# A change to a kernel

A Trainium2 kernel in raw Bass. Each change is traced through the code before it is run; then its result is given, and at the end why.

## The inputs

From the reference program:

~~~python
D_MODEL = 1024
BATCH = 1
SEQ = 512
DEPTH = 2
D_MIX = D_MODEL
D_LRU = D_MIX // 2
H_LRU = 8
LRU_BLK = D_LRU // H_LRU
CONV_W = 4
LRU_C = 8.0
D_NSA = D_MIX - D_LRU
HEAD_DIM = 64
N_HEADS = D_NSA // HEAD_DIM
N_KV = 2
GROUP = N_HEADS // N_KV
KV_W = N_KV * HEAD_DIM
CMP_LEN = 32
CMP_STRIDE = 16
CMP_HID = 256
SLC_BLK = 64
SLC_TOPK = 16
WINDOW = 512
WIN_QBLK = 128
SLC_QBLK = 64
ROPE_THETA = 10000.0
EPS = 1e-6
NEG = -1e30
FORCE_BONUS = 1e4
SCALE = HEAD_DIM ** -0.5
D_IN = 2 * D_LRU + 2 * D_NSA + 6 * KV_W + 3 * N_HEADS
kernel_name = 'hymba_griffin_nsa_hybrid'
F32 = jnp.float32
_drawn_inputs = setup_inputs
def setup_inputs(seed: int = 0) -> dict:
    key = jax.random.key(seed)
    ks = jax.random.split(key, 20)
    nrm = lambda k, shape, scale: jax.random.normal(k, shape, dtype=F32) * scale
    u = jax.random.uniform(ks[7], (DEPTH, D_LRU), dtype=F32, minval=0.9, maxval=0.999)
    a0 = u ** (1.0 / LRU_C)
    return {
        'x': nrm(ks[0], (BATCH, SEQ, D_MODEL), 1.0),
        'norm_g': 1.0 + nrm(ks[1], (DEPTH, D_MODEL), 0.02),
        'w_in': nrm(ks[2], (DEPTH, D_MODEL, D_IN), D_MODEL ** -0.5),
        'conv_w': nrm(ks[3], (DEPTH, CONV_W, D_LRU), CONV_W ** -0.5),
        'conv_b': nrm(ks[4], (DEPTH, D_LRU), 0.02),
        'lru_wa': nrm(ks[5], (DEPTH, H_LRU, LRU_BLK, LRU_BLK), LRU_BLK ** -0.5),
        'lru_ba': nrm(ks[6], (DEPTH, D_LRU), 0.02),
        'lru_wi': nrm(ks[8], (DEPTH, H_LRU, LRU_BLK, LRU_BLK), LRU_BLK ** -0.5),
        'lru_bi': nrm(ks[9], (DEPTH, D_LRU), 0.02),
        'lru_lambda': jnp.log(a0) - jnp.log1p(-a0),
        'cmp_pos_k': nrm(ks[10], (DEPTH, CMP_LEN, HEAD_DIM), 0.1),
        'cmp_pos_v': nrm(ks[11], (DEPTH, CMP_LEN, HEAD_DIM), 0.1),
        'cmp_k_w1': nrm(ks[12], (DEPTH, CMP_LEN * HEAD_DIM, CMP_HID), (CMP_LEN * HEAD_DIM) ** -0.5),
        'cmp_k_w2': nrm(ks[13], (DEPTH, CMP_HID, HEAD_DIM), CMP_HID ** -0.5),
        'cmp_v_w1': nrm(ks[14], (DEPTH, CMP_LEN * HEAD_DIM, CMP_HID), (CMP_LEN * HEAD_DIM) ** -0.5),
        'cmp_v_w2': nrm(ks[15], (DEPTH, CMP_HID, HEAD_DIM), CMP_HID ** -0.5),
        'w_out': nrm(ks[16], (DEPTH, D_MIX, D_MODEL), D_MIX ** -0.5),
        'final_g': 1.0 + nrm(ks[17], (D_MODEL,), 0.02),
    }
def setup_inputs(seed=0):
    import zlib
    import numpy as np
    out = dict(_drawn_inputs(seed))
    spreads = {}
    factors = {'norm_g': 4.944,
     'lru_ba': 8.0,
     'lru_bi': 8.0,
     'cmp_pos_k': 8.0,
     'cmp_pos_v': 3.366,
     'final_g': 2.875}
    for name, (base, spread) in spreads.items():
        noise = np.random.default_rng([zlib.crc32(name.encode()), seed]).standard_normal(out[name].shape)
        drawn = base * np.exp(spread * noise) if base else spread * noise
        out[name] = __import__('jax').numpy.asarray(drawn.astype(out[name].dtype))
    for name, factor in factors.items():
        out[name] = (out[name] * factor).astype(out[name].dtype)
    return out
~~~

## The kernel

This version passes the check below. Parts that the changes do not touch are left out, as marked.

~~~python
from contextlib import ExitStack
import numpy as np
import concourse.bass as bass
from concourse import mybir
F32, F32R, BF16 = mybir.dt.float32, mybir.dt.float32r, mybir.dt.bfloat16
ALU, ACT, AX = mybir.AluOpType, mybir.ActivationFunctionType, mybir.AxisListType
P = 128
D_MODEL, SEQ, DEPTH = 1024, 512, 2
D_LRU = D_NSA = 512
LRU_BLK, CONV_W = 64, 4
HD, N_KV, GROUP = 64, 2, 4
CMP_LEN, CMP_STRIDE, CMP_HID = 32, 16, 256
EPS, BIG = 1e-6, 1e30
KT = D_MODEL // P
TT = SEQ // P
CT = D_LRU // P
NC = SEQ // CMP_STRIDE - CMP_LEN // CMP_STRIDE + 1
NPAIR = CMP_LEN // 2
NBLK = N_KV * NC
NCOL = NBLK + 2
HT = CMP_HID // P
COL_U, COL_GL, COL_Q, COL_GN = 0, 512, 1024, 1536
COL_KC, COL_VC, COL_KS, COL_VS, COL_KW, COL_VW, COL_GATE = 2048, 2176, 2304, 2432, 2560, 2688, 2816
N_GATE, GATE_COLS = 24, 32
PG, PFG, PCW, PCB, PBA, PBI, PLAM, NPAR = 0, 16, 24, 56, 64, 72, 80, 88
N_STAGE, N_RING, N_PT, N_E, N_SWP = 4, 3, 3, 6, 2
N_PAIR_COL = 2 * P
FIRST_PIECES = (5, 6)
ROUND_PIECES = ((3,) * 4 + (2,) * 14 + (1,) * 6, (4,) * 4 + (3,) * 12 + (2,) * 8)
SECOND_PIECES, ROUND_AHEAD, TILE_GAP = 2, 2, 12
X_AHEAD, X_ON_ACT, N_WARM = 3, (3, 5, 7), 20
FIRST, SECOND, LAST = "kc", "vc", "vw"
GROUPS = [(0, 0), (0, 1), (0, 2), (1, 2), (1, 0), (1, 1), (2, 0), (2, 2), (2, 1), (3, 2), (3, 0), (3, 1)]
def group_order(i):
    return [group for group in GROUPS if group[0] == i]
def group_end(key):
    if key[0] == "C":
        return (key[1], 2) if key[2] == 1 else None
    return key[1:3] if key[3:] == (1, key[1]) else None
def probs_before(i, b, pair):
    if i == 0:
        return []
    if i == 1 or (i, b) == (2, 0):
        return [(i - 1, 0, pair), (i - 1, 1, pair)]
    return [(i, 0, pair)] if b else [(i - 1, 1, pair)]
def score_steps():
    steps = []
    for i in range(TT):
        heads = [(pair, r) for pair in range(2) for r in range(2)]
        if i < 2:
            n = 2 - i
            steps += [(i, (0, 1), tuple(heads[at:at + n])) for at in range(0, 4, n)]
        else:
            steps += [(i, (b,), (head,)) for b in range(2) for head in heads]
    return steps
def parts(step):
    return [(b, *head) for head in step[2] for b in step[1]]
def exp_parts(step, n):
    if len(step[1]) == 1:
        return [(0, n)]
    return [(at, g) for at, part in enumerate(parts(step)) if part[0] == n for g in range(N_KV)]
def tile_rounds():
    rounds = []
    for i, b in GROUPS:
        if b == 2:
            rounds.append([("C", i, pair) for pair in range(2)])
        elif i == 0:
            rounds += [] if b else [[("P", i, 0, pair, 0), ("P", i, 1, pair, 0)] for pair in range(2)]
        elif i == 1:
            rounds += [] if b else [[("P", i, c, pair, k) for k in range(2)] for pair in range(2) for c in range(2)]
        else:
            tiles = [("P", i, b, pair, k) for pair in range(2) for k in range(i + 1)]
            rounds += [tiles[at:at + 2] for at in range(0, len(tiles), 2)]
    return rounds
def attention(l):
# ... lines 76 to 80 left out
    taken = 0
    def fill(n):
        nonlocal taken
        out = []
# ... lines 85 to 97 left out
        def put(st):
            nonlocal silus
            out.append(st)
            if st[0] == "SG":
                silus += 1
        def finish(n, i):
            due.setdefault(n, []).append(("Y", l, i))
            due.setdefault(n + 2, []).append(("YH", l, "n", i))
            due.setdefault(n + 5, []).append(("YL", l, "n", i))
# ... lines 107 to 144 left out
    turned = {key[1:4]: n for n, tiles in enumerate(rounds) for key in tiles if key[0] == "P"}
    def score(n):
        if not ahead:
            return []
        if any(turned[unit] > n for b, pair, _ in parts(ahead[0]) for unit in probs_before(ahead[0][0], b, pair)):
            return []
        return [ahead.pop(0)]
    def exps(step):
        return [("EX", l, step, n) for n in range(2)]
    ahead.pop(0)
    second = ahead.pop(0)
    s = [*fill(2), ("TURN", l, LAST), ("TURNE", l, LAST), *fill(FIRST_PIECES[l] - 2), ("S", l, second), ("MX", l, second, 0),
         ("MX", l, second, 1), *fill(SECOND_PIECES), *exps(second), ("CS2", l)]
    late, needed, due_coefs, owed = [], [], [], []
    for n, tiles in enumerate(rounds):
        woven_in = fill(ROUND_PIECES[l][n])
        if tiles[0][1:4] in needed:
            s += late + woven_in[:ROUND_AHEAD] + [("T", l, tiles[0]), ("T", l, tiles[1])] + woven_in[ROUND_AHEAD:]
# ... lines 163 to 167 left out
        due_coefs += [key[1:3] for key in tiles if key[0] == "P" and key[3:] == (1 if key[1] else 0, 0)]
# ... lines 169 to 174 left out
        s += [("W", l, tile) for tile in tiles]
    return put_later(s + fill(len(pieces)))
def schedule():
    s = []
    for l in range(DEPTH):
        def z(name, early=()):
            if early:
                s.extend([("ZP", l, name, 0, KT // 2), *((st[0], l, *st[1:]) for st in early), ("ZP", l, name, KT // 2, KT)])
            else:
                s.append(("ZP", l, name, 0, KT))
            s.extend([("Z", l, name), ("HI", l)])
        def c1(kv, *parts):
            s.extend(("C1", l, kv, part) for part in parts)
        def add(*steps):
            s.extend((st[0], l, *st[1:]) for st in steps)
# ... lines 190 to 260 left out
def stem(name):
    return name.rstrip("0123")
def ends_chunk(st):
    return st[0] in ("Z", "ON") or (st[0] == "F" and st[2] == KT - 1)
def chunk_of(st):
    return st[1] if st[0] == "F" else st
class Plan:
    def __init__(self, sched):
# ... lines 269 to 309 left out
        for at, st in enumerate(sched):
            if ends_chunk(st):
                for later in sched[at + 1:]:
                    if ends_chunk(later):
                        break
                    if later[0] == "C1":
                        self.loads.append(later)
                self.loads += self.split[n:n + 1]
                n += 1
# ... lines 319 to 339 left out
        self.turn_no = {key: n for n, key in enumerate(self.turns)}
        self.data = [key for key in self.turns if key[1] != "B"]
        self.data_no = {key: n for n, key in enumerate(self.data)}
        self.groups = [st[1:] for st in sched if st[0] == "O"]
        self.group_no = {key: n for n, key in enumerate(self.groups)}
        self.coefs = [st[1:] for st in sched if st[0] == "K"]
        self.coef_no = {key: n for n, key in enumerate(self.coefs)}
        self.silus = {key: n for n, key in enumerate(st[1:] for st in sched if st[0] == "SG")}
        self.staged_at, count = {}, [0] * N_STAGE
        for n, key in enumerate(self.loads):
            count[n % N_STAGE] += 16 * self.pieces(key)
            self.staged_at[key] = count[n % N_STAGE]
    @staticmethod
    def pieces(key):
        if key[0] in ("ON", "OT"):
            return 2
        return 2 if key[0] == "Z" and stem(key[2]) in ("q", "gn") else 1
    @staticmethod
    def z_keys(key):
        return [key] if key[0] == "Z" else [(key[0], key[1], 2 * key[2] + mm) for mm in range(2)]
    @staticmethod
    def use(uses, key, who, banks):
        def last(bank):
            return max((n for n, u in enumerate(uses) if u[2] == bank), default=-1)
        bank = min(range(banks), key=last)
        uses.append((key, who, bank, last(bank)))
    def freed(self, uses, n):
        who = uses[n][1]
        return who, sum(u[1] == who for u in uses[:n + 1])
def hybrid_trunk(nc, x, norm_g, w_in, conv_w, conv_b, lru_wa, lru_ba, lru_wi, lru_bi, lru_lambda,
                 cmp_pos_k, cmp_pos_v, cmp_k_w1, cmp_k_w2, cmp_v_w1, cmp_v_w2, w_out, final_g,
                 rope_cos, rope_sin, out):
    sched = schedule()
    plan = Plan(sched)
    split_no, load_no, z_no, aux_no, e_no = plan.split_no, plan.load_no, plan.z_no, plan.aux_no, plan.e_no
    rope_no, step_no, turn_no, data_no, group_no = plan.rope_no, plan.step_no, plan.turn_no, plan.data_no, plan.group_no
    ctx = ExitStack()
    with ctx:
        def sb(name, shape, dt=F32):
            return ctx.enter_context(nc.sbuf_tensor(name, shape, dt))
        def sem(name):
            return ctx.enter_context(nc.semaphore(name))
        def psum(name, n):
            return [ctx.enter_context(nc.psum_tensor(f"{name}{k}", [P, SEQ], F32)) for k in range(n)]
        xT = sb("xT", [P, KT, SEQ])
        h_hi, h_lo = sb("h_hi", [P, KT, SEQ], F32R), sb("h_lo", [P, KT, SEQ], F32R)
        y_hi, y_lo = sb("y_hi", [P, CT, SEQ], F32R), sb("y_lo", [P, CT, SEQ], F32R)
        stage = sb("stage", [P, N_STAGE, KT * P])
        w_hi, w_lo = sb("w_hi", [P, N_RING, KT * P], F32R), sb("w_lo", [P, N_RING, KT * P], F32R)
        probs = sb("probs", [P, 8, SEQ])
        probsT = sb("probsT", [P, N_PT + 1, SEQ])
        q_st = sb("q_st", [P, 8, SEQ], F32R)
        k_st = sb("k_st", [P, 2, 2, SEQ], F32R)
        v_sb = sb("v_sb", [P, 2, TT, P])
        silu_g = sb("silu_g", [P, 4, SEQ])
        cosT, sinT = sb("cosT", [P, SEQ]), sb("sinT", [P, SEQ])
        ident, ones = sb("ident", [P, P]), sb("ones", [P, P])
        ident_b, causal_b = sb("ident_b", [P, 2, P], BF16), sb("causal_b", [P, 2, P], BF16)
        E = sb("E", [P, N_E, SEQ])
        swp = sb("swp", [P, N_SWP, SEQ])
        rstd, pick = sb("rstd", [P, SEQ]), sb("pick", [P, N_GATE])
        gate_w = sb("gate_w", [P, KT, GATE_COLS])
        upad = sb("upad", [P, SEQ + CONV_W - 1])
        cmpb = sb("cmpb", [P, NPAIR * NCOL])
        w_gates = sb("w_gates", [P, CT, 2 * LRU_BLK])
        w2 = sb("w2", [P, 2, HT, HD])
        par, posT = sb("par", [P, NPAR]), sb("posT", [P, 2, DEPTH, NPAIR])
        hb, hid = sb("hb", [P, HT, NCOL]), sb("hid", [P, HT, NBLK])
        halves, fold = sb("halves", [P, CMP_HID]), sb("fold", [P, NCOL])
        kc_bd, vc_sb = sb("kc_bd", [P, N_KV * NC]), sb("vc_sb", [NC, N_KV, HD])
        mask_c, row_ok = sb("mask_c", [P, TT, NC]), sb("row_ok", [P, TT])
        gates = sb("gates", [P, TT, N_GATE])
        mn, rs, coef = sb("mn", [P, 2, N_KV, 4]), sb("rs", [P, 2, 2, 8]), sb("coef", [P, 8])
        mnc, rsc = sb("mnc", [P, TT, 8]), sb("rsc", [P, TT, 8])
        soft = sb("soft", [P, 5, 8])
        nsp, psp = sb("nsp", [P, 8]), sb("psp", [P, 8])
        hba, hbi = sb("hba", [P, 8]), sb("hbi", [P, 8])
        ms, mhalf, rt = sb("ms", [P, TT]), sb("mhalf", [P, TT]), sb("rt", [P, TT])
        x_sq, table = sb("x_sq", [P, TT]), sb("table", [P, 1])
        par_row, pos_row = E[:, 0, 0:P], E[:, 0, P:2 * P]
        flat = cmpb[:, :].rearrange("p (j c) -> p j c", c=NCOL)
        sc = cmpb[:, 0:TT * 8 * NC].rearrange("p (i h c) -> p i h c", i=TT, c=NC)
        fin_sq, fin_ms, fin_rt = sb("fin_sq", [P, TT, 2]), sb("fin_ms", [P, TT]), sb("fin_rt", [P, TT])
        x_tok = probs[:, :, :].rearrange("p (t a) n -> p t (a n)", t=TT)
        dump = [E[:, 2:4, :], E[:, 4:6, :], silu_g[:, 0:2, :], silu_g[:, 2:4, :]]
        sq_tmp, sq_acc, spread_c = swp[:, 0, :], upad[:, CONV_W - 1:], upad[:, CONV_W - 1:]
        diag = probs[:, 0, :]
        UC, A = [probs[:, 0, :], probs[:, 1, :]], [probs[:, 2, :], probs[:, 3, :]]
        M, IU = [probs[:, 4, :], probs[:, 5, :]], [probs[:, 6, :], probs[:, 7, :]]
        THR, THI, TH, SQ = (probsT[:, n, :] for n in range(4))
        wide_c = probsT[:, N_PT, :]
        yn_hi, yn_lo = q_st[:, 0:GROUP, :], q_st[:, GROUP:2 * GROUP, :]
        z_ps, s_ps, t_ps = psum("z_ps", 2), psum("s_ps", 2), psum("t_ps", 2)
        (o_ps,), (a_ps,) = psum("o_ps", 1), psum("a_ps", 1)
        x_banks = [*t_ps, s_ps[0]]
        o_banks, z_banks, aux_banks = [o_ps, a_ps], [*z_ps, o_ps], [a_ps, s_ps[1]]
        x_in = [sem(f"x_in{c}") for c in range(TT)]
        norm_in, par_in, tab_in, small_in = sem("norm_in"), sem("par_in"), sem("tab_in"), sem("small_in")
        x_turned, x_copied, x_copied_act, x_squared, x_mean = sem("x_turned"), sem("x_copied"), sem("x_copied_act"), sem("x_squared"), sem("x_mean")
        staged = [sem(f"staged{k}") for k in range(N_STAGE)]
        stored = sem("stored")
        hi_split, lo_dve, cmp_used = sem("hi_split"), sem("lo_dve"), sem("cmp_used")
        z_full, z_dve = sem("z_full"), sem("z_dve")
        gates_full, gates_read = sem("gates_full"), sem("gates_read")
        a_full, a_dve, a_act = sem("a_full"), sem("a_dve"), sem("a_act")
        s_full, t_full = sem("s_full"), sem("t_full")
        dve_link, pool_link = sem("dve_link"), sem("pool_link")
        first_consts = sem("first_consts")
        consts, lam_ok, exp_lam, lru_par = sem("consts"), sem("lam_ok"), sem("exp_lam"), sem("lru_par")
        x_new, h_hi_ok, h_lo_ok = sem("x_new"), sem("h_hi_ok"), sem("h_lo_ok")
        squared, sq_added, root_ok, diag_ok = sem("squared"), sem("sq_added"), sem("root_ok"), sem("diag_ok")
        gate_tanh, silu_ok = sem("gate_tanh"), sem("silu_ok")
        conv_ok, a_ok, th_ok, sq_ok, m_ok, root_m = sem("conv_ok"), sem("a_ok"), sem("th_ok"), sem("sq_ok"), sem("m_ok"), sem("root_m")
        ylru_ok, ylru_hi, ylru_lo = sem("ylru_ok"), sem("ylru_hi"), sem("ylru_lo")
        flat_ok, flat_act, hid_in, hid_tanh, hid_ok = sem("flat_ok"), sem("flat_act"), sem("hid_in"), sem("hid_tanh"), sem("hid_ok")
# ... lines 455 to 463 left out
        N_CONST = 7
        def wait_x(eng, m):
            on_act = sum(k in X_ON_ACT for k in range(m + 1))
            if m in X_ON_ACT:
                eng.wait_ge(x_copied_act, on_act)
            else:
                eng.wait_ge(x_copied, m + 1 - on_act)
        def wait_z(eng, key):
            before = plan.z[z_no[key]][3]
            if before >= 0:
                who, count = plan.freed(plan.z, before)
                eng.wait_ge(z_free[who], count)
        def wait_aux(eng, key):
            before = plan.aux[aux_no[key]][3]
            if before >= 0:
                who, count = plan.freed(plan.aux, before)
                eng.wait_ge(a_free[who], count)
        def z_bank(key):
            return z_banks[plan.z[z_no[key]][2]]
        def aux_bank(key):
            return aux_banks[plan.aux[aux_no[key]][2]]
        def e_slot(key):
            return E[:, e_no[key] % N_E, :]
        def stage_of(key):
            return stage[:, load_no[key] % N_STAGE, :]
        def gate_part(key):
            return stage_of(key)[:, 0:KT * GATE_COLS].rearrange("p (k n) -> p k n", k=KT)
        def hi_count(n):
            return sum(key[2] != "gate" for key in plan.split[:n + 1])
        def split_into(n):
            key, slot = plan.split[n], n % N_RING
            if key[0] == "OT":
                return [h[:, 2 * key[2]:2 * key[2] + 2, :].rearrange("p a n -> p (a n)") for h in (h_hi, h_lo)]
            return [w_hi[:, slot, :], w_lo[:, slot, :]]
        def fin_half(t, c):
            return xT[:, c * CT:(c + 1) * CT, t * P:(t + 1) * P]
        def out_half(t, c):
            return out[0][t * P:(t + 1) * P, c * SEQ:(c + 1) * SEQ].rearrange("p (m j) -> p m j", j=P)
        def per_layer(things, l):
            return len(things) // DEPTH * l
        def wait_low(eng, n):
            eng.wait_ge(lo_dve, n + 1)
        def prob_cols(i, b):
            return b * (i + 1) * P if i < 2 else 0
        def wait_turned(eng, key):
            d = data_no[key]
            eng.wait_ge(pt_dve if d % 2 else pt_act, d // 2 + 1)
        def wait_turn_bank(eng, n):
            if n >= 2:
                old = plan.turns[n - 2]
                if old[1] == "B":
                    eng.wait_ge(spread_ok, plan.coef_no[(old[0], old[2], old[3])] + 1)
                else:
                    wait_turned(eng, old)
        def o_bank(l, i, b):
            return o_banks[group_no[(l, i, b)] % 2]
# ... lines 520 to 535 left out
        def x_part(eng, c):
            cols = slice(c * 2 * P, (c + 1) * 2 * P)
            eng.dma_start(x_tok[:, :, cols], x[0].rearrange("(t p) n -> p t n", p=P)[:, :, cols]).then_inc(x_in[c], 16)
        def chunk_done(n):
            return z_no[plan.z_keys(plan.split[n])[-1]] + 1
# ... lines 541 to 599 left out
                else:
                    sync.wait_ge(gates_full, 2 * CT * l)
                    sync.wait_ge(a_dve, plan.freed(plan.aux, aux_no[("HID", l - 1, 1)])[1])
                for ab, w in enumerate((lru_wa, lru_wi)):
                    for h in range(2):
                        at = (ab ^ h) * LRU_BLK
                        sync.dma_start(w_gates[h * HD:(h + 1) * HD, :, at:at + LRU_BLK],
                                       w[l].rearrange("(t h) i j -> h i t j", h=2)[h]).then_inc(small_in, 16)
                for kv, w in enumerate((cmp_k_w2, cmp_v_w2)):
                    sync.dma_start(w2[:, kv, :, :], w[l].rearrange("(m p) d -> p m d", p=P)).then_inc(small_in, 16)
            x_part(sync, 0)
            load(0)
            x_part(sync, 2)
            load(1)
            load(2)
            for at, src in ((PFG, final_g.rearrange("(m p) -> m p", p=P)),
                            (PCW, conv_w.rearrange("l j (t p) -> (l j t) p", p=P)),
                            (PCB, conv_b.rearrange("l (t p) -> (l t) p", p=P)),
                            (PBA, lru_ba.rearrange("l (t p) -> (l t) p", p=P)),
                            (PLAM, lru_lambda.rearrange("l (t p) -> (l t) p", p=P))):
                sync.dma_start(par_row[at:at + src.shape[0], :], src).then_inc(par_in, 16)
            for h in range(2):
                sync.dma_start(par_row[PBI:PLAM, (1 - h) * LRU_BLK:(2 - h) * LRU_BLK],
                              lru_bi.rearrange("l (t h i) -> h (l t) i", t=CT, h=2)[h]).then_inc(par_in, 16)
            for kv, pos in enumerate((cmp_pos_k, cmp_pos_v)):
                n = DEPTH * NPAIR
                sync.dma_start(pos_row[kv * n:(kv + 1) * n, :],
                               pos.rearrange("l (j h) d -> (l j) (h d)", h=2)).then_inc(par_in, 16)
            load(3)
            sync.dma_start(cosT[:, :], rope_cos).then_inc(tab_in, 16)
            for a in range(4):
                sync.dma_start(sinT[32 * a:32 * a + 32, :], rope_sin[32 * (a ^ 1):32 * (a ^ 1) + 32, :]).then_inc(tab_in, 16)
            small_weights(0)
            for n in range(N_STAGE, len(plan.loads)):
                load(n)
                if plan.loads[n][0] == "OL" and plan.loads[n][2] == 0 and plan.loads[n][1] + 1 < DEPTH:
                    small_weights(plan.loads[n][1] + 1)
            sync.wait_ge(rot_ok, len(plan.rope))
            for c, tab in enumerate((cosT, sinT)):
                sync.dma_start(tab[:, :], final_g[c * SEQ:(c + 1) * SEQ].partition_broadcast(P)).then_inc(fin_g, 16)
            for t in range(TT):
                for c, done in enumerate((fin_act, fin_dve)):
                    if t < TT - 1 or c == 1:
                        sync.wait_ge(done, t + 1)
                        sync.dma_start(out_half(t, c), fin_half(t, c)).then_inc(stored, 16)
            sync.wait_ge(stored, 16 * 2 * TT)
        @block.gpsimd
        def _(pool):
            links = [0]
            def link(ins):
                links[0] += 1
                ins.then_inc(pool_link, 1)
                pool.wait_ge(pool_link, links[0])
            link(pool.memset(ident[:, :], 0.0))
            link(pool.affine_select(out=ident[:, :], in_=ident[:, :], compare_op=ALU.not_equal, fill=1.0,
                                    base=0, pattern=[[-1, P]], channel_multiplier=1))
            pool.memset(ones[:, :], 1.0).then_inc(first_consts, 1)
            link(pool.memset(ident_b[:, :, :], 0.0))
            for h in range(2):
                rows = slice(h * HD, (h + 1) * HD)
                link(pool.affine_select(out=ident_b[rows, :, :], in_=ident_b[rows, :, :], compare_op=ALU.not_equal, fill=1.0, base=0,
                                        pattern=[[HD, 2], [-1, P]], channel_multiplier=1))
            gate_rows = ident[:, :].rearrange("p (j n) -> p j n", n=GATE_COLS)[:, :, GATE_COLS - N_GATE:GATE_COLS]
            link(pool.tensor_tensor(pick[:, :], gate_rows[:, 0, :], gate_rows[:, 1, :], ALU.add))
            link(pool.tensor_tensor(pick[:, :], pick[:, :], gate_rows[:, 2, :], ALU.add))
            pool.tensor_tensor(pick[:, :], pick[:, :], gate_rows[:, 3, :], ALU.add).then_inc(consts, 1)
            pool.tensor_tensor(fold[:, :], ident[:, 0:NCOL], ident[:, NCOL:2 * NCOL], ALU.add).then_inc(consts, 1)
            link(pool.memset(causal_b[:, :, :], 0.0))
            for h in range(2):
                rows = slice(h * HD, (h + 1) * HD)
                link(pool.affine_select(out=causal_b[rows, :, :], in_=causal_b[rows, :, :], compare_op=ALU.is_ge, fill=BIG, base=0,
                                        pattern=[[HD, 2], [-1, P]], channel_multiplier=1))
            link(pool.memset(mask_c[:, :, :], 0.0))
            pool.affine_select(out=mask_c[:, :, :], in_=mask_c[:, :, :], compare_op=ALU.is_ge, fill=BIG,
                               base=-(CMP_LEN - 1), pattern=[[P, TT], [-CMP_STRIDE, NC]],
                               channel_multiplier=1).then_inc(consts, 1)
            link(pool.memset(row_ok[:, :], 1.0))
            pool.affine_select(out=row_ok[:, :], in_=row_ok[:, :], compare_op=ALU.is_ge, fill=0.0,
                               base=-(CMP_LEN - 1), pattern=[[P, TT]], channel_multiplier=1).then_inc(consts, 1)
            pool.memset(kc_bd[:, :], 0.0).then_inc(consts, 1)
            pool.memset(mhalf[:, :], -0.5).then_inc(consts, 1)
            pool.memset(upad[:, 0:CONV_W - 1], 0.0).then_inc(consts, 1)
            pool.wait_ge(consts, N_CONST)
            def add_square(tag, m):
                n = tag * KT + m
                pool.wait_ge(squared, n + 1)
                if m == 0:
                    pool.tensor_copy(sq_acc, sq_tmp).then_inc(sq_added, 1)
                else:
                    pool.wait_ge(sq_added, n)
                    pool.tensor_tensor(sq_acc, sq_acc, sq_tmp, ALU.add).then_inc(sq_added, 1)
            def root(tag):
                if tag < 0:
                    pool.wait_ge(x_mean, 1)
                else:
                    pool.wait_ge(a_dve, plan.freed(plan.aux, aux_no[("ss", tag)])[1])
                pool.tensor_tensor(rt[:, :], ms[:, :], mhalf[:, :], ALU.pow).then_inc(root_ok, 1)
            root(-1)
            for st in sched:
                kind = st[0]
                if kind == "ON":
                    for m in (2 * st[2], 2 * st[2] + 1):
                        add_square(st[1], m)
                elif kind == "NORM":
                    root(st[1])
                elif kind == "SWAP":
                    _, l, name = st
                    n = rope_no[(l, name)]
                    pool.wait_ge(z_dve, plan.freed(plan.z, z_no[("Z", l, name)])[1])
                    if n >= N_SWP:
                        pool.wait_ge(rot_ok, n - N_SWP + 1)
                    if name == "ks" and l >= 1:
                        pool.wait_ge(sq_added, KT * l)
                    for a in range(4):
                        pool.dma_start(swp[32 * a:32 * a + 32, n % N_SWP, :],
                                       e_slot((l, name))[32 * (a ^ 1):32 * (a ^ 1) + 32, :]).then_inc(swapped[n % N_SWP], 16)
                elif kind == "FMEAN":
                    t = st[2]
                    pool.wait_ge(fin_mean, t + 1)
                    pool.tensor_tensor(fin_rt[:, t:t + 1], fin_ms[:, t:t + 1], mhalf[:, 0:1], ALU.pow).then_inc(fin_root, 1)
        @block.scalar
        def _(act):
            def split_hi(n):
                key = plan.split[n]
                if key[2] == "gate":
                    return
                act.wait_ge(staged[load_no[key] % N_STAGE], plan.staged_at[key])
                if key[0] == "OT":
                    act.wait_ge(z_full, z_no[("Z", key[1], f"gn{GROUP - 1}")] + 1)
                elif n >= N_RING:
                    act.wait_ge(z_full, chunk_done(n - N_RING))
                act.activation(split_into(n)[0], stage_of(key), ACT.Copy).then_inc(hi_split, 1)
            def norm_tile(tag, m):
                n = tag * KT + m
                if tag + 1 < DEPTH:
                    col = PG + KT + n
                    act.activation(h_hi[:, m, :], xT[:, m, :], ACT.Copy, scale=par[:, col:col + 1]).then_inc(h_hi_ok, 1)
                if n >= 1:
                    act.wait_ge(sq_added, n)
                act.activation(sq_tmp, xT[:, m, :], ACT.Square).then_inc(squared, 1)
            def rstd_in(tag):
                act.wait_ge(a_full, aux_no[("rb", tag)] + 1)
                act.activation(rstd[:, :], aux_bank(("rb", tag))[:, :], ACT.Copy).then_inc(a_act, 1)
            def evicted(l, name):
                act.wait_ge(z_dve, plan.freed(plan.z, z_no[("Z", l, name)])[1])
# ... lines 745 to 750 left out
            def x_squares(t):
                act.activation(dump[t].rearrange("p a n -> p (a n)"), x_tok[:, t, :], ACT.Square,
                               accum_out=x_sq[:, t:t + 1]).then_inc(x_squared, 1)
# ... lines 754 to 769 left out
            for st in sched:
# ... lines 771 to 878 left out
                elif kind == "T":
                    key = (st[1], *st[2])
                    if key[1] != "B" and data_no[key] % 2 == 0:
                        n, d, rows = turn_no[key], data_no[key], P if key[1] == "P" else NC
                        act.wait_ge(t_full, n + 1)
                        if d >= N_PT:
                            act.wait_ge(pv_done, d - N_PT + 1)
                        act.activation(probsT[0:rows, d % N_PT, :], t_ps[n % 2][0:rows, :], ACT.Copy).then_inc(pt_act, 1)
                    elif key[1] == "B":
                        l, _, i, b = key
# ... lines 889 to 913 left out
        def _(dve):
            links = [0]
            def link(ins):
                links[0] += 1
                ins.then_inc(dve_link, 1)
                dve.wait_ge(dve_link, links[0])
            def square_mean(t):
                dve.wait_ge(fin_squared, 2 * t + 2)
                dve.scalar_tensor_tensor(out=fin_ms[:, t:t + 1], in0=fin_sq[:, t, 0:1], scalar=EPS, in1=fin_sq[:, t, 1:2],
                                         op0=ALU.add, op1=ALU.add).then_inc(fin_mean, 1)
            def h_low(tag, m):
                n = (tag + 1) * KT + m
                dve.wait_ge(h_hi_ok, n + 1)
                dve.scalar_tensor_tensor(out=h_lo[:, m, :], in0=xT[:, m, :], scalar=par[:, PG + n:PG + n + 1],
                                         in1=h_hi[:, m, :].bitcast(F32), op0=ALU.mult, op1=ALU.subtract).then_inc(h_lo_ok, 1)
            def split_lo(n):
                key = plan.split[n]
                if key[2] == "gate":
# ... lines 932 to 934 left out
                    scale = par[:, PG + KT * key[1]:PG + KT * (key[1] + 1)].rearrange("p (k a) -> p k a", a=1)
                    dve.tensor_tensor(gate_w[:, :, :], gate_part(key), scale.to_broadcast([P, KT, GATE_COLS]),
                                      ALU.mult).then_inc(lo_dve, 1)
                    return
# ... lines 939 to 941 left out
            def mean_square(tag):
                dve.wait_ge(a_full, aux_no[("ss", tag)] + 1)
                dve.tensor_scalar(ms[:, :], aux_bank(("ss", tag))[:, 0:TT], 1.0 / D_MODEL, EPS, ALU.mult, ALU.add).then_inc(a_dve, 1)
            def diagonal(tag):
                dve.wait_ge(root_ok, tag + 2)
                for t in range(TT):
                    ins = dve.tensor_scalar(diag[:, t * P:(t + 1) * P], ident[:, :], rt[:, t:t + 1], None, ALU.mult)
                ins.then_inc(diag_ok, 1)
# ... lines 950 to 985 left out
            def lambda_in():
                dve.wait_ge(a_dve, 3)
                dve.tensor_scalar(hba[:, :], par[:, PBA:PBA + 8], 0.5, None, ALU.mult)
                dve.tensor_scalar(hbi[:, :], par[:, PBI:PBI + 8], 0.5, None, ALU.mult)
                link(dve.tensor_scalar(LG, lam, -1.0, None, ALU.mult))
                dve.tensor_tensor(soft[:, 1, :], lam, LG, ALU.max).then_inc(lam_ok, 1)
# ... lines 992 to 1007 left out
            def x_copy(m):
                dve.wait_ge(x_turned, m + 1)
                dve.tensor_copy(xT[:, m, :], x_banks[m % X_AHEAD][:, :]).then_inc(x_copied, 1)
# ... lines 1011 to 1022 left out
            dve.wait_ge(x_squared, TT)
            dve.tensor_scalar(ms[:, :], x_sq[:, :], 1.0 / D_MODEL, EPS, ALU.mult, ALU.add).then_inc(x_mean, 1)
            diagonal(-1)
            dve.wait_ge(a_full, aux_no["params"] + 1)
            dve.tensor_copy(par[:, DEPTH * KT:NPAR], aux_bank("params")[:, DEPTH * KT:NPAR]).then_inc(a_dve, 1)
# ... lines 1028 to 1032 left out
            def spread(v):
                return v[:, :, :].rearrange("p i (h a) -> p (i h) a", a=1).to_broadcast([P, TT * 8, NC])
            for st in sched:
                kind = st[0]
# ... lines 1037 to 1068 left out
                    def tap(j):
                        c = PCW + (CONV_W * l + j) * CT + t
                        return upad[:, j:j + SEQ], par[:, c:c + 1]
# ... lines 1072 to 1105 left out
                elif kind == "FLAT":
                    _, l, kv = st
                    flat_in(dve, l, kv, 1)
                    pos = posT[:, kv, l, :].rearrange("p (j a) -> p j a", a=1).to_broadcast([P, NPAIR, NCOL - NBLK])
                    dve.tensor_copy(flat[:, :, NBLK:NCOL], pos).then_inc(flat_ok, 1)
                elif kind == "SILU1":
# ... lines 1112 to 1135 left out
                elif kind == "CMPE":
# ... lines 1137 to 1139 left out
                    dve.tensor_tensor(sc[:, :, 2 * r:2 * r + 2, :],
                                      aux_bank(key)[:, 0:TT * N_KV * NC].rearrange("p (i g c) -> p i g c", i=TT, g=N_KV),
                                      mask_c[:, :, :].rearrange("p i (a c) -> p i a c", a=1).to_broadcast([P, TT, N_KV, NC]),
                                      ALU.add).then_inc(a_dve, 1)
                elif kind == "ROPE":
# ... lines 1145 to 1172 left out
                elif kind == "CS2":
# ... lines 1174 to 1180 left out
                    link(dve.tensor_tensor(rsc[:, :, :], rsc[:, :, :],
                                           row_ok[:, :].rearrange("p (i a) -> p i a", a=1).to_broadcast([P, TT, 8]), ALU.mult))
                    dve.tensor_tensor(sc3, sc3, spread(rsc), ALU.mult).then_inc(cs_ok, 1)
                elif kind == "MX":
                    _, l, step, g = st
                    m, many, W = step_no[(l, *step)], len(parts(step)), P * (step[0] + 1)
                    if g == 0 and m >= 2:
                        dve.wait_ge(exp_ok, plan.exps[m - 1])
                    dve.wait_ge(s_full, N_KV * m + g + 1)
                    dve.tensor_reduce(mn[:, m % 2, g, 0:many], s_ps[g][:, 0:many * W].rearrange("p (h w) -> p h w", h=many),
                                      AX.X, ALU.min).then_inc(min_ok, 1)
                elif kind == "T":
                    key = (st[1], *st[2])
                    if key[1] != "B" and data_no[key] % 2 == 1:
                        n, d, rows = turn_no[key], data_no[key], P if key[1] == "P" else NC
                        dve.wait_ge(t_full, n + 1)
                        if d >= N_PT:
                            dve.wait_ge(pv_done, d - N_PT + 1)
                        dve.tensor_copy(probsT[0:rows, d % N_PT, :], t_ps[n % 2][0:rows, :]).then_inc(pt_dve, 1)
                elif kind == "K":
                    _, l, i, b = st
# ... lines 1202 to 1209 left out
                    link(dve.tensor_tensor(c8, c8, gate, ALU.mult))
                    c = coef[:, :].rearrange("p (h a) -> p h a", a=1).to_broadcast([P, 2 * GROUP, HD])
                    dve.tensor_copy(wide_c.rearrange("p (h a) -> p h a", a=HD), c).then_inc(coef_ok, 1)
                elif kind == "O":
# ... lines 1214 to 1246 left out
                elif kind == "NORM":
                    mean_square(st[1])
                    diagonal(st[1])
                elif kind == "GE":
                    _, l, t, c = st
# ... lines 1252 to 1267 left out
        def _(pe):
            def z_piece(key, p):
# ... lines 1270 to 1288 left out
                bank = z_bank(out)[:, :]
                pe.matmul(bank, w_hi[:, slot, at:at + P], x_hi, start=first, stop=False)
                pe.matmul(bank, w_hi[:, slot, at:at + P], x_lo, start=False, stop=False)
                ins = pe.matmul(bank, w_lo[:, slot, at:at + P], x_hi, start=False, stop=last)
                if last:
                    ins.then_inc(z_full, 1)
            def gate_chunk(key):
                n = split_no[key]
                bank = z_bank(key)
                wait_low(pe, n)
                wait_z(pe, key)
                for step in range(KT // 4):
                    for j in range(4):
                        k = 4 * step + j
                        ins = pe.matmul(bank[j * GATE_COLS:(j + 1) * GATE_COLS, :], gate_w[:, k, :], xT[:, k, :],
                                        start=(step == 0), stop=(step == KT // 4 - 1), skip_group_check=True)
                ins.then_inc(z_full, 1)
            def out_piece(l, t, c, k):
                key = ("G", l, t, c)
                bank = z_bank(key)
                if k == 0:
                    wait_z(pe, key)
                    pe.wait_ge(z_dve, plan.freed(plan.z, z_no[("OL", l, KT - 1)])[1])
                    pe.wait_ge(ynsa_lo, TT * l + t + 1)
                    for m in range(CT):
                        pe.matmul(bank[:, m * P:(m + 1) * P], xT[:, c * CT + m, t * P:(t + 1) * P], ident[:, :], is_transpose=True,
                                  start=(m == 0), stop=False, skip_group_check=True)
                n = split_no[("OT", l, k)]
                pe.wait_ge(hi_split, hi_count(n))
                wait_low(pe, n)
                hi, lo = (y[:, k, t * P:(t + 1) * P] for y in (yn_hi, yn_lo))
                pe.matmul(bank[:, :], hi, h_hi[:, 2 * k + c, :], start=False, stop=False, skip_group_check=True)
                pe.matmul(bank[:, :], lo, h_hi[:, 2 * k + c, :], start=False, stop=False, skip_group_check=True)
                ins = pe.matmul(bank[:, :], hi, h_lo[:, 2 * k + c, :], start=False, stop=(k == CT - 1), skip_group_check=True)
                if k == CT - 1:
                    ins.then_inc(z_full, 1)
            def sum_squares(tag):
                wait_aux(pe, ("ss", tag))
                pe.wait_ge(o_done, per_layer(plan.groups, tag + 1))
                pe.wait_ge(exp_ok, plan.exps[per_layer(plan.steps, tag + 1)])
                pe.wait_ge(sq_added, KT * (tag + 1))
                for t in range(TT):
                    ins = pe.matmul(aux_bank(("ss", tag))[:, t:t + 1], sq_acc[:, t * P:(t + 1) * P], ones[:, 0:1], start=True, stop=True)
                ins.then_inc(a_full, 1)
            def spread_rstd(tag):
                wait_aux(pe, ("rb", tag))
                pe.wait_ge(diag_ok, tag + 2)
                pe.matmul(aux_bank(("rb", tag))[:, :], ones[:, :], diag, start=True, stop=True).then_inc(a_full, 1)
            def scores(l, step):
                i, branches, heads = step
                m, W = step_no[(l, *step)], P * (i + 1)
                if m >= 1:
                    pe.wait_ge(exp_ok, plan.exps[m])
                if m == per_layer(plan.steps, l):
                    pe.wait_ge(consts, N_CONST)
                    pe.wait_ge(a_dve, plan.freed(plan.aux, aux_no[("CMP", l, "q3")])[1])
                if i == 0:
                    last = rope_no[(l, f"q{max(2 * pair + r for pair, r in heads)}")]
                    pe.wait_ge(rope_hi, last + 1)
                    pe.wait_ge(rope_lo, last + 1)
                many, wide = len(parts(step)), len(branches) * W
                for at, (pair, r) in enumerate(heads):
                    q = 2 * pair + r
                    for part, (of_q, of_k) in enumerate(((0, 0), (0, 1), (1, 0))):
                        for g in range(N_KV):
                            rows = slice(g * HD, (g + 1) * HD)
                            keys = k_st[rows, :, of_k, 0:W] if len(branches) == 2 else k_st[rows, branches[0], of_k, 0:W]
                            pe.matmul(s_ps[g][:, at * wide:(at + 1) * wide], q_st[rows, GROUP * of_q + q, i * P:(i + 1) * P],
                                      keys, start=(at == 0 and part == 0), stop=False, skip_group_check=True)
                for a in range(2):
                    for g in range(N_KV):
                        rows = slice(g * HD, (g + 1) * HD)
                        diagonal = s_ps[g][:, 0:many * W].rearrange("p (h w) -> p h w", h=many)[:, :, W - P + a * HD:W]
                        later = causal_b[rows, a, a * HD:P].rearrange("p (h c) -> p h c", h=1).to_broadcast([HD, many, P - a * HD])
                        ins = pe.matmul(diagonal, ident_b[rows, a, :], later, start=False, stop=(a == 1),
                                  skip_group_check=True)
                        if a == 1:
                            ins.then_inc(s_full, 1)
            def turn(key):
                l, n = key[0], turn_no[key]
                bank = t_ps[n % 2]
                wait_turn_bank(pe, n)
                if key[1] == "P":
                    _, _, i, b, pair, k = key
                    c0 = prob_cols(i, b) + k * P
                    if k == 0:
                        pe.wait_ge(exp_ok, plan.exps_of[(l, i, b, pair)])
                    for j in range(4):
                        ins = pe.transpose(bank[:, j * P:(j + 1) * P], probs[:, 4 * pair + j, c0:c0 + P], ident[:, :])
                elif key[1] == "C":
                    _, _, i, pair = key
                    pe.wait_ge(cs_ok, l + 1)
                    for j in range(4):
                        ins = pe.transpose(bank[0:NC, j * P:(j + 1) * P], sc[:, i, 2 * (2 * pair + j % 2) + j // 2, :], ident[:, :])
                else:
                    _, _, i, b = key
                    pe.wait_ge(coef_ok, plan.coef_no[(l, i, b)] + 1)
                    for r in range(GROUP):
                        ins = pe.transpose(bank[:, r * P:(r + 1) * P], wide_c[:, r * P:(r + 1) * P], ident[:, :])
                ins.then_inc(t_full, 1)
            def weigh(key):
                l, d = key[0], data_no[key]
                wait_turned(pe, key)
                if key[1] == "P":
                    _, _, i, b, pair, k = key
                    last = pair == 1 and k == i
                else:
                    _, _, i, pair = key
                    b, k, last = 2, 0, pair == 1
                first = pair == 0 and k == 0
                group = group_no[(l, i, b)]
                if first and group >= 2:
                    pe.wait_ge(o_done, group - 1)
                if first and group - per_layer(plan.groups, l) < 2:
                    pe.wait_ge(z_dve, plan.freed(plan.z, z_no[("Z", l, LAST)])[1])
                    pe.wait_ge(a_act, plan.freed(plan.aux, aux_no[("TURN", l, LAST)])[1])
                for g in range(N_KV):
                    if b < 2:
                        v, rows = v_sb[:, b, k, g * HD:(g + 1) * HD], P
                    else:
                        v, rows = vc_sb[:, g, :], NC
                    ins = pe.matmul(o_bank(l, i, b)[g * HD:(g + 1) * HD, pair * N_PAIR_COL:(pair + 1) * N_PAIR_COL], v,
                                    probsT[0:rows, d % N_PT, g * 2 * P:(g + 1) * 2 * P],
                                    start=first, stop=last, skip_group_check=True)
                ins.then_inc(pv_done, 1)
            def turn_x(m):
                if m % 2 == 0:
                    pe.wait_ge(x_in[m // 2], 16)
                if m >= X_AHEAD:
                    wait_x(pe, m - X_AHEAD)
                for t in range(TT):
                    ins = pe.transpose(x_banks[m % X_AHEAD][:, t * P:(t + 1) * P], x_tok[:, t, m * P:(m + 1) * P], ident[:, :])
                ins.then_inc(x_turned, 1)
            def turn_params():
                pe.wait_ge(par_in, 16 * 9)
                pe.transpose(aux_bank("params")[:, 0:NPAR], par_row[0:NPAR, :], ident[0:NPAR, 0:NPAR]).then_inc(a_full, 1)
                wait_aux(pe, "pos")
                n_pos = 2 * DEPTH * NPAIR
                pe.transpose(aux_bank("pos")[:, 0:n_pos], pos_row[0:n_pos, :], ident[0:n_pos, 0:n_pos]).then_inc(a_full, 1)
# ... lines 1428 to 1433 left out
            for st in sched:
# ... lines 1435 to 1455 left out
                elif kind == "GATES":
# ... lines 1457 to 1461 left out
                    for h in range(2):
                        if n >= 1:
                            pe.wait_ge(gates_read, 4 * n - 2 + 2 * h)
                        rows = slice(h * LRU_BLK, (h + 1) * LRU_BLK)
                        pe.matmul(t_ps[h][:, :], w_gates[rows, t, :], UC[t % 2][rows, :], start=True, stop=True).then_inc(gates_full, 1)
                elif kind == "C1":
                    _, l, kv, part = st
# ... lines 1469 to 1536 left out
_INS = ["x", "norm_g", "w_in", "conv_w", "conv_b", "lru_wa", "lru_ba", "lru_wi", "lru_bi", "lru_lambda",
        "cmp_pos_k", "cmp_pos_v", "cmp_k_w1", "cmp_k_w2", "cmp_v_w1", "cmp_v_w2", "w_out", "final_g"]
def rope_tables():
    inv = np.float32(1.0) / np.float32(10000.0) ** (np.arange(0, HD, 2, dtype=np.float32) / np.float32(HD))
    ang = (np.arange(SEQ, dtype=np.float32)[:, None] * inv[None, :].astype(np.float32)).astype(np.float32)
    c, s = np.cos(ang).T.astype(np.float32), np.sin(ang).T.astype(np.float32)
    return np.ascontiguousarray(np.concatenate([c] * 4)), np.ascontiguousarray(np.concatenate([s, -s] * 2))
def kernel(**inputs):
    import concourse.bacc as bacc
    from concourse.bass_utils import run_bass_kernel_spmd
    nc = bacc.Bacc("TRN2", target_bir_lowering=False, num_devices=1)
    arrays, args = {}, []
    named = [(name, np.ascontiguousarray(inputs[name])) for name in _INS]
    for name, a in [*named, *zip(("rope_cos", "rope_sin"), rope_tables())]:
        arrays[f"in_{name}"] = a
        args.append(nc.dram_tensor(f"in_{name}", a.shape, mybir.dt.from_np(a.dtype), kind="ExternalInput").ap())
    args.append(nc.dram_tensor("out", (1, SEQ, D_MODEL), F32, kind="ExternalOutput").ap())
    hybrid_trunk(nc, *args)
    return run_bass_kernel_spmd(nc, [arrays], core_ids=[0]).results[0]["out"]
~~~

## The check

Each version is built for the chip and then run in the instruction-level simulator with its race detector on. The run must end, and the outputs must be finite and agree with the reference within bounds. A version can fail by a data race, a semaphore race, a deadlock, NaN or inf, wrong values, a read of memory that it has not written, or a refusal by the build. The simulator fills memory that was never written with NaN and refuses most reads of bytes that still belong to an earlier tile.

## Change 1, to the kernel above

~~~diff
--- before.py
+++ after.py
@@ -2,7 +2,7 @@
 import numpy as np
 import concourse.bass as bass
 from concourse import mybir
-F32, F32R, BF16 = mybir.dt.float32, mybir.dt.float32r, mybir.dt.bfloat16
+F32, F32R = mybir.dt.float32, mybir.dt.float32r
 ALU, ACT, AX = mybir.AluOpType, mybir.ActivationFunctionType, mybir.AxisListType
 P = 128
 D_MODEL, SEQ, DEPTH = 1024, 512, 2
@@ -10,7 +10,7 @@
 LRU_BLK, CONV_W = 64, 4
 HD, N_KV, GROUP = 64, 2, 4
 CMP_LEN, CMP_STRIDE, CMP_HID = 32, 16, 256
-EPS, BIG = 1e-6, 1e30
+EPS, BIG, BIG_R = 1e-6, 1e30, 2.0 ** 100
 KT = D_MODEL // P
 TT = SEQ // P
 CT = D_LRU // P
@@ -394,7 +394,7 @@
         silu_g = sb("silu_g", [P, 4, SEQ])
         cosT, sinT = sb("cosT", [P, SEQ]), sb("sinT", [P, SEQ])
         ident, ones = sb("ident", [P, P]), sb("ones", [P, P])
-        ident_b, causal_b = sb("ident_b", [P, 2, P], BF16), sb("causal_b", [P, 2, P], BF16)
+        ident_r, causal_r = sb("ident_r", [P, 2, P], F32R), sb("causal_r", [P, 2, P], F32R)
         E = sb("E", [P, N_E, SEQ])
         swp = sb("swp", [P, N_SWP, SEQ])
         rstd, pick = sb("rstd", [P, SEQ]), sb("pick", [P, N_GATE])
@@ -654,20 +654,20 @@
             link(pool.affine_select(out=ident[:, :], in_=ident[:, :], compare_op=ALU.not_equal, fill=1.0,
                                     base=0, pattern=[[-1, P]], channel_multiplier=1))
             pool.memset(ones[:, :], 1.0).then_inc(first_consts, 1)
-            link(pool.memset(ident_b[:, :, :], 0.0))
+            link(pool.memset(ident_r[:, :, :].bitcast(F32), 0.0))
             for h in range(2):
                 rows = slice(h * HD, (h + 1) * HD)
-                link(pool.affine_select(out=ident_b[rows, :, :], in_=ident_b[rows, :, :], compare_op=ALU.not_equal, fill=1.0, base=0,
+                link(pool.affine_select(out=ident_r[rows, :, :], in_=ident_r[rows, :, :].bitcast(F32), compare_op=ALU.not_equal, fill=1.0, base=0,
                                         pattern=[[HD, 2], [-1, P]], channel_multiplier=1))
             gate_rows = ident[:, :].rearrange("p (j n) -> p j n", n=GATE_COLS)[:, :, GATE_COLS - N_GATE:GATE_COLS]
             link(pool.tensor_tensor(pick[:, :], gate_rows[:, 0, :], gate_rows[:, 1, :], ALU.add))
             link(pool.tensor_tensor(pick[:, :], pick[:, :], gate_rows[:, 2, :], ALU.add))
             pool.tensor_tensor(pick[:, :], pick[:, :], gate_rows[:, 3, :], ALU.add).then_inc(consts, 1)
             pool.tensor_tensor(fold[:, :], ident[:, 0:NCOL], ident[:, NCOL:2 * NCOL], ALU.add).then_inc(consts, 1)
-            link(pool.memset(causal_b[:, :, :], 0.0))
+            link(pool.memset(causal_r[:, :, :].bitcast(F32), 0.0))
             for h in range(2):
                 rows = slice(h * HD, (h + 1) * HD)
-                link(pool.affine_select(out=causal_b[rows, :, :], in_=causal_b[rows, :, :], compare_op=ALU.is_ge, fill=BIG, base=0,
+                link(pool.affine_select(out=causal_r[rows, :, :], in_=causal_r[rows, :, :].bitcast(F32), compare_op=ALU.is_ge, fill=BIG_R, base=0,
                                         pattern=[[HD, 2], [-1, P]], channel_multiplier=1))
             link(pool.memset(mask_c[:, :, :], 0.0))
             pool.affine_select(out=mask_c[:, :, :], in_=mask_c[:, :, :], compare_op=ALU.is_ge, fill=BIG,
@@ -1359,8 +1359,8 @@
                     for g in range(N_KV):
                         rows = slice(g * HD, (g + 1) * HD)
                         diagonal = s_ps[g][:, 0:many * W].rearrange("p (h w) -> p h w", h=many)[:, :, W - P + a * HD:W]
-                        later = causal_b[rows, a, a * HD:P].rearrange("p (h c) -> p h c", h=1).to_broadcast([HD, many, P - a * HD])
-                        ins = pe.matmul(diagonal, ident_b[rows, a, :], later, start=False, stop=(a == 1),
+                        later = causal_r[rows, a, a * HD:P].rearrange("p (h c) -> p h c", h=1).to_broadcast([HD, many, P - a * HD])
+                        ins = pe.matmul(diagonal, ident_r[rows, a, :], later, start=False, stop=(a == 1),
                                   skip_group_check=True)
                         if a == 1:
                             ins.then_inc(s_full, 1)
~~~

### Trace

1. The diff, in order.
 - Header: `BF16` is dropped. `BIG_R = 2.0 ** 100` is added beside `BIG`, which stays 1e30.
 - Allocation: `ident_b, causal_b` ([P, 2, P] BF16) become `ident_r, causal_r` ([P, 2, P] F32R) in SBUF.
 - gpsimd: the two memsets now write through `.bitcast(F32)`. The four affine_selects read a F32 view and write F32R, and the causal fill is `BIG_R`.
 - tensor, `scores`: the closing matmuls into `s_ps[g]` take F32R stationary and moving operands. No semaphore changes.

2. Space. Each pair of masks took 2 × 256 × 2 = 1024 bytes per partition and now takes 2 × 256 × 4 = 2048.
 Printed `sb` lines in bytes:
 - xT 16384, h 32768, y 16384, stage 16384, w 24576: 106496.
 - probs 16384, probsT 8192, q_st 16384, k_st 8192, v_sb 4096, silu_g 8192: 167936.
 - cos and sin 4096, ident and ones 1024, the new pair 2048: 175104.
 - E 12288, swp 4096, rstd 2048, pick 96: 193632.
 - gate_w 1024, upad 2060, cmpb 16·64·4 = 4096, w_gates 2048, w2 1024: 203884.
 - par 352, posT 256, hb 512, hid 496, halves 1024, fold 256, kc_bd 248, vc_sb 512: 207540.
 - mask_c 496, row_ok 16, gates 384, and small ones of about 900: 209336.
 The Trainium skill's SBUF page gives about 208 KiB usable, which is 212992. Some 3656 bytes remain. Rounding the small tensors to 32 bytes would cost a few hundred. Lines 455 to 463 are left out, and no allocation is assumed there. PSUM stays at 2+2+2+1+1 = 8 banks. The sum fits.

3. Who writes the masks, and are all bytes written? `link(pool.memset(ident_r[:, :, :].bitcast(F32), 0.0))` covers 128 × 256 words. F32 and F32R are both 4 bytes, so the view has the same shape. Then h = 0 writes rows 0-63 and h = 1 rows 64-127, both over all 256 columns. Every word is therefore last written by an instruction whose output dtype is F32R. The same holds for `causal_r`. No unwritten word remains.

4. Order on the Pool queue. Does a select read before the memset lands? `link` attaches `then_inc(pool_link, 1)` and then waits for `links[0]`: each memset and each select completes before the next Pool instruction. The Trainium skill's GPSIMD page warns that consecutive Pool instructions are no barrier between cores. Here a wait on the producer's semaphore stands between them. In place, input and output have the same address and 4-byte step, so each element is read and rewritten at one place. That closes.

5. Order to the PE. `if m == per_layer(plan.steps, l): pe.wait_ge(consts, N_CONST)`. The increments of `consts` are pick, fold, mask_c, row_ok, kc_bd, mhalf and upad: 7. pick is issued after the waits on both `ident_r` selects, mask_c after the waits on both `causal_r` selects. Reaching 7 needs all seven, hence both masks are complete. Layer 0's first score step has m = 0 and meets the wait before its matmuls, and later steps follow it on the PE queue. Nothing rewrites the masks later, so no WAR arises.

6. Values in the select. Identity: condition p + 64·a − c not equal 0 keeps the zero, equality fills 1.0. For rows 64-127 the select runs on a slice with the same pattern, base and multiplier as before. Causal: negative values take `BIG_R`. Does the change of constant survive F32R rounding? 1.0, 0 and 2^100 are powers of two or zero, so any shorter mantissa holds them exactly. 2^100 ≈ 1.27e30 is finite in fp32. 1e30 has a long mantissa and would not be exact, which explains the new constant.

7. The matmul by hand. i = 0: `score_steps` gives n = 2 heads, two branches, so `many` = 4, W = 128, 512 columns.
 - a = 0: stationary `ident_r[rows, 0, :]` is [64, 128], moving is [64, 4, 128] by broadcast, 512 columns, output `[:, :, 0:128]`.
 - a = 1: moving is `causal_r[rows, 1, 64:128]` broadcast to [64, 4, 64], 256 columns, output columns 64 to 127 of each part.
 i = 1: one head, two branches, `many` = 2, W = 256, outputs at 128:256 and 192:256.
 i = 3: `many` = 1, W = 512, output at 384:512 and then 448:512.
 All counts are even, all at most 512, and one bank each.

8. Operand legality on TensorE. Is F32R with K = 64 at start partitions 0 or 64 already in use? `q_st[rows, ...]` and `k_st[rows, ...]` are both F32R on the same rows with M = 128, so stationary and moving match in dtype and in row position. Both new operands come from SBUF at the same start partition. A zero-step broadcast dimension is an ordinary element step. F32R is paired with F32R, so no mixed pair appears. That closes for the matmul itself.

9. Accumulation. Only the first score matmul of a bank has `start=True`, and score matmuls cover all `many`·W columns before the mask matmuls. The bits of the mask's columns are set, so `start=False` adds. Each output sums 64 products, one of them 1 × 2^100 or 1 × 0. No infinity or NaN arises. Score plus 2^100 absorbs the score, and the row minimum from `ALU.min` comes from unmasked entries, because the diagonal itself is always kept. The exponent's argument is then about −1.27e30, giving 0 as with 1e30. The exp lines are left out, and the magnitude moves only by a factor of 1.27.

10. Would a builder check refuse F32 bytes read as F32R? The last writer of every byte has F32R output (step 3), which is the form other F32R operands such as `h_hi` are made in, by an instruction with an F32R `out`. The memset's F32 view is wholly overwritten before any matmul. Whether a builder check looks at overwritten writers too, or restricts a Pool select's F32R output, the Trainium skill does not say. This remains an unsettled risk, with no printed line that shows a refusal.

11. Stale names. The printed uses of `ident_b`, `causal_b` and `BF16` are all replaced. `mask_c` keeps `BIG` on purpose, as it is F32.

12. Weighing. Space, order, coverage, shapes and values all close. The riskiest new access is the PE's read of `causal_r` as F32R. It is closed by the selects with F32R `out` over all rows and by the wait on `consts`. What is left is a refusal of the memset-then-select production of F32R data, possible but unsupported by the printed lines. The forecast is a pass.

Verdict before the run: it passes the check (chance of passing: 68 in 100).

### Result

The version passed the check. It also gave the right result on a Trainium2 chip.

## Why change 1 passed

A near version was refused by the build:

~~~text
AssertionError: memset: ap has dtype dt.float32r, which MEMSET cannot write (the compiler back end fails NEFF generation with NCC_IXCG864, an ISA check); memset a float32 bitcast of the access pattern instead, ap.bitcast(dt.float32), which fills it with the constant's float32 bits (a float32r matmul truncates the low 12 mantissa bits of whatever the tile holds)
  line 1554, in kernel: hybrid_trunk(nc, *args)
  line 646, in hybrid_trunk: @block.gpsimd
  line 657, in _: link(pool.memset(ident_b[:, :, :], 0.0))
~~~

From that version to this one (the hunks that bear on the fault; 3 others are left out):

~~~diff
--- before.py
+++ after.py
@@ -395,5 +395,5 @@
         cosT, sinT = sb("cosT", [P, SEQ]), sb("sinT", [P, SEQ])
         ident, ones = sb("ident", [P, P]), sb("ones", [P, P])
-        ident_b, causal_b = sb("ident_b", [P, 2, P], F32R), sb("causal_b", [P, 2, P], F32R)
+        ident_r, causal_r = sb("ident_r", [P, 2, P], F32R), sb("causal_r", [P, 2, P], F32R)
         E = sb("E", [P, N_E, SEQ])
         swp = sb("swp", [P, N_SWP, SEQ])
@@ -655,8 +655,8 @@
                                     base=0, pattern=[[-1, P]], channel_multiplier=1))
             pool.memset(ones[:, :], 1.0).then_inc(first_consts, 1)
-            link(pool.memset(ident_b[:, :, :], 0.0))
+            link(pool.memset(ident_r[:, :, :].bitcast(F32), 0.0))
             for h in range(2):
                 rows = slice(h * HD, (h + 1) * HD)
-                link(pool.affine_select(out=ident_b[rows, :, :], in_=ident_b[rows, :, :], compare_op=ALU.not_equal, fill=1.0, base=0,
+                link(pool.affine_select(out=ident_r[rows, :, :], in_=ident_r[rows, :, :].bitcast(F32), compare_op=ALU.not_equal, fill=1.0, base=0,
                                         pattern=[[HD, 2], [-1, P]], channel_multiplier=1))
             gate_rows = ident[:, :].rearrange("p (j n) -> p j n", n=GATE_COLS)[:, :, GATE_COLS - N_GATE:GATE_COLS]
@@ -665,8 +665,8 @@
             pool.tensor_tensor(pick[:, :], pick[:, :], gate_rows[:, 3, :], ALU.add).then_inc(consts, 1)
             pool.tensor_tensor(fold[:, :], ident[:, 0:NCOL], ident[:, NCOL:2 * NCOL], ALU.add).then_inc(consts, 1)
-            link(pool.memset(causal_b[:, :, :], 0.0))
+            link(pool.memset(causal_r[:, :, :].bitcast(F32), 0.0))
             for h in range(2):
                 rows = slice(h * HD, (h + 1) * HD)
-                link(pool.affine_select(out=causal_b[rows, :, :], in_=causal_b[rows, :, :], compare_op=ALU.is_ge, fill=BIG, base=0,
+                link(pool.affine_select(out=causal_r[rows, :, :], in_=causal_r[rows, :, :].bitcast(F32), compare_op=ALU.is_ge, fill=BIG_R, base=0,
                                         pattern=[[HD, 2], [-1, P]], channel_multiplier=1))
             link(pool.memset(mask_c[:, :, :], 0.0))
~~~

The place most likely to break is how the F32R masks get their zeros. The message states the rule: MEMSET cannot write a `float32r` access pattern (NCC_IXCG864), and the remedy is to memset a float32 bitcast. This version does that with `link(pool.memset(ident_r[:, :, :].bitcast(F32), 0.0))` and the same form for `causal_r`. The view has the same 256 words per partition, so coverage is unchanged.

The near version declared the masks F32R but issued `link(pool.memset(ident_b[:, :, :], 0.0))`, the line the message names. Its `causal_b` memset has the same form and would likely be refused too (not run; the build stopped first).

After the memset, two selects with an F32R `out` rewrite all 128 rows of each mask, each completed through `pool_link`. The first score step waits on `consts` for 7: the increments of `pick` and `fold` come after the waits on the `ident_r` selects, and the other five come after the waits on both masks' selects. The message also says that an F32R matmul truncates the low 12 mantissa bits; 0, 1.0 and the new fill `BIG_R` lose nothing by that.

The trace in hindsight. The forecast was right. Steps 3 to 5 carried it: full coverage, linked writes and the seven `consts` increments, which recount correctly, as does step 2's 209336 bytes.

Step 9 is false in "Each output sums 64 products, one of them 1 × 2^100 or 1 × 0": the a = 0 stationary has ones only for output rows 0 to 63 and a = 1 only for 64 to 127, so in each matmul the other half of the rows sums 64 zero products. The finite result stands.

Step 3 noted the F32 view without the MEMSET rule that requires it. For this kernel the pass settles step 10's doubt: the overwritten float32 memsets and the F32R select output were accepted. Steps 2 and 9 partly rested on left-out lines.

To carry over. When a matmul mask is changed from BF16 to F32R, check that every memset of it goes through a float32 bitcast, that the later producers have F32R outputs, and that its constants survive the loss of 12 mantissa bits.
